# A change to a kernel

A Trainium2 kernel in Tile. Each change is traced through the code before it is run; then its result is given, and at the end why.

## The inputs

From the reference program:

~~~python
D_MODEL = 1024
BATCH = 1
SEQ = 512
DEPTH = 1
MIX_WIDTH = D_MODEL
MLSTM_WIDTH = D_MODEL // 2
MLSTM_HEADS = 4
MLSTM_HEAD_DIM = MLSTM_WIDTH // MLSTM_HEADS
CHUNK = 64
CONV_WIDTH = 4
POOL_WIDTH = MIX_WIDTH - MLSTM_WIDTH
POOL_WINDOWS = (2, 4, 8, 16)
POOL_GROUP = POOL_WIDTH // len(POOL_WINDOWS)
N_IN = 4 * MLSTM_WIDTH + 2 * MLSTM_HEADS + POOL_WIDTH
MEM_LEN = 256
XATTN_HEADS = 4
XATTN_HEAD_DIM = D_MODEL // XATTN_HEADS
N_EXPERTS = 16
N_GROUPS = 4
EXPERTS_PER_GROUP = N_EXPERTS // N_GROUPS
TOP_K = 2
D_EXPERT = D_MODEL // 4
MOE_BLOCK = 128
DEEPNORM_ALPHA = (2 * DEPTH) ** 0.25
DEEPNORM_BETA = (8 * DEPTH) ** -0.25
LN_EPS = 1e-5
GRID_W = 64
CTX_LEN = 256
N_MIXERS = 3
HY_ORDER = 2
HY_FILTER_WIDTH = 64
HY_EMB_DIM = 33
HY_INNER_MLPS = 2
HY_DECAY_TARGET = 1e-2
HY_SHORT_DECAY_PCT = 0.3
HY_LONG_DECAY_PCT = 1.5
RW_HEAD_DIM = 64
RW_HEADS = D_MODEL // RW_HEAD_DIM
RW_DECAY_LORA = max(32, int(round(1.8 * D_MODEL ** 0.5 / 32)) * 32)
RW_GN_EPS = 64e-5
def setup_inputs(seed=0):
    out = dict(first_inputs(seed))
    for name, value in second_inputs(seed + 1).items():
        if name != "x":
            out[name + "_2"] = value
    return out
def setup_inputs(seed=0):
    import zlib
    import numpy as np
    out = dict(_drawn_inputs(seed))
    spreads = {}
    factors = {'b_i': 64.0,
     'head_norm_g': 4.231,
     'router_bias': 2.877,
     'ln_moe_b': 2.857,
     'hy_b_in_2': 3.639,
     'hy_conv_b_2': 3.456,
     'hy_f_b1_2': 2.795,
     'hy_f_freq_2': 8.0,
     'hy_b_out_2': 3.732,
     'pool_scale': 3.311}
    for name, (base, spread) in spreads.items():
        noise = np.random.default_rng([zlib.crc32(name.encode()), seed]).standard_normal(out[name].shape)
        drawn = base * np.exp(spread * noise) if base else spread * noise
        out[name] = __import__('jax').numpy.asarray(drawn.astype(out[name].dtype))
    for name, factor in factors.items():
        out[name] = (out[name] * factor).astype(out[name].dtype)
    return out
~~~

## The kernel

This version passes the check below. Parts that the changes do not touch are left out, as marked.

~~~python
import math
from contextlib import contextmanager, nullcontext
import numpy as np
import concourse.bass as bass
import concourse.tile as tile
from concourse import mybir
F32 = mybir.dt.float32
F32R = mybir.dt.float32r
BF16 = mybir.dt.bfloat16
I32 = mybir.dt.int32
AF = mybir.ActivationFunctionType
ALU = mybir.AluOpType
AX = mybir.AxisListType
PSUM = bass.MemoryType.PSUM
DRAM = bass.MemoryType.DRAM
P = 128
S = 512
D = 1024
E = 16
NS = 64
CAP = 128
ALPHA = 2.0 ** 0.25
A1 = ()
DN = 4
TE = 13
A2 = (0,)
PERM = np.concatenate([np.arange(256), np.arange(511, 255, -1)])
def _cols(w, n=P):
    k, m = w.shape
    return w.reshape(k // P, P, m // n, n).transpose(2, 1, 0, 3)
def _rows(w, kk=2, n=512):
    k, m = w.shape
    return w.reshape(k // P // kk, kk, P, m // n, n).transpose(3, 0, 2, 1, 4).reshape(-1, P, kk, n)
def _pc(v):
    return v.reshape(-1, P).T
def _pad_cols(w, n):
    k, m = w.shape
    z = np.zeros((P, k // P, n), np.float32)
    z[:, :, :m] = w.reshape(k // P, P, m).transpose(1, 0, 2)
    return z
def _constants():
    c = {}
    c["ident"] = np.eye(P)
    c["tri"] = np.triu(np.ones((P, P)), 1)
    sg = np.zeros((P, 2, 4))
    sr = np.zeros((P, 16))
    for g in range(4):
        for h in range(4):
            sg[32 * g + h, 0, h] = 1
            sg[32 * g + 4 + h, 1, h] = 1
        for e in range(E):
            sr[32 * g + e, e] = 1
    c["sg"], c["sr"] = sg, sr
    sh = np.zeros((4, 4, P))
    for h in range(4):
        sh[h, h] = 1
    c["sh"] = sh
    pinv = np.zeros((P, 4, 16))
    for g, w in enumerate((2, 4, 8, 16)):
        pinv[:, g] = 1.0 / np.minimum(np.arange(1, 17), w)
    c["pinv"] = pinv
    rows, gw = S // 64, 64
    r = np.repeat(np.arange(rows), gw).astype(np.float64)
    q = np.tile(np.arange(gw), rows).astype(np.float64)
    om = 1.0 / (10000.0 ** (np.arange(256) / 256.0))
    place = np.concatenate([r == i for i in range(rows)] + [q == i for i in range(gw)] + [r >= 0]).reshape(-1, S)
    c["place"] = place[:, PERM].reshape(-1, 4, P)
    table = np.zeros((rows + gw, D))
    for n, m, o in ((rows, 0, 0), (gw, rows, 512)):
        a = np.arange(n)[:, None] * om
        table[m:m + n, o:o + 512] = np.concatenate([np.sin(a), np.cos(a)], 1)
    c["table"] = table
    j = np.arange(1, 257)
    tt = np.concatenate([j, 512 - j])
    tt[511] = 0
    f = np.linspace(1e-4, 15, 16).astype(np.float32).astype(np.float64)
    ang = f[None] * (2.0 * math.pi * tt / S)[:, None]
    c["feat"] = np.concatenate([(tt / (S - 1.0))[:, None], np.cos(ang), -np.sin(ang)], 1).T
    dl = np.abs(np.linspace(math.log(1e-2) / 1.5, math.log(1e-2) / 0.3, D))
    win = np.exp(-(tt / (S - 1.0))[:, None] * dl[None])
    win[511] = 0.0
    c["win"] = win.reshape(4, P, 2, 512).transpose(2, 1, 0, 3)
    fc = np.concatenate([np.arange(0, 512, 2), np.arange(1, 512, 2)]).astype(np.float64)
    fs = fc.copy()
# ... lines 85 to 108 left out
    eb[:, 2] = np.tile([4.0, 3.0, 2.0, 1.0], 4)
# ... lines 110 to 112 left out
def layout(i):
# ... lines 114 to 143 left out
    o["modb"] = g["mod_b_2"]
    o["wh"] = _cols(g["hy_w_in_2"][0])
    o["hbc"] = np.stack([_pc(g["hy_b_in_2"][0]), _pc(g["hy_conv_b_2"][0])]
                        + [_pc(g["hy_conv_w_2"][0, t]) for t in range(3)], 2)
    o["fw1"] = g["hy_f_w1_2"][0]
    o["fbq"] = np.stack([g["hy_f_b1_2"][0], g["hy_f_b2_2"][0, 0], g["hy_f_b2_2"][0, 1],
                         g["hy_f_freq_2"][0]], 1)
    o["fw2"] = g["hy_f_w2_2"][0].transpose(1, 0, 2)
    f3 = g["hy_f_w3_2"][0].reshape(64, 2, 2048)
    o["fw3"] = np.concatenate([f3, f3], 0)
    o["fbias"] = g["hy_f_bias_2"][0].reshape(1, 2048)
    o["who"] = _rows(g["hy_w_out_2"][0])
    o["rw2"] = _pad_cols(g["moe_router_2"][0], 32)
    w1 = g["moe_w1_2"][0].reshape(E, 8, P, 4, 512).transpose(0, 3, 2, 1, 4)
    w3 = g["moe_w3_2"][0].reshape(E, 8, P, 4, 512).transpose(0, 3, 2, 1, 4)
    o["w13"] = np.stack([w1[:, 0], w1[:, 1], w3[:, 0], w3[:, 1], w1[:, 2], w1[:, 3], w3[:, 2], w3[:, 3]], 1)
    o["w2"] = g["moe_w2_2"][0].reshape(E, 4, 4, P, D).transpose(0, 1, 3, 2, 4)
    return {k: np.ascontiguousarray(v, dtype=np.float32) for k, v in o.items()}
class Sp:
    def __init__(self, h, l):
        self.h, self.l = h, l
    def __getitem__(self, i):
        return Sp(self.h[i], self.l[i])
class Halves:
    def __init__(self, parts):
        self.parts = parts
    def __getitem__(self, i):
        return self.parts[i[1] // 4][(i[0], i[1] % 4) + tuple(i[2:])]
class Builder:
    def __init__(self, tc, T, out, dbg=None, upto=99):
        self.tc, self.nc, self.T, self.out = tc, tc.nc, T, out
        self.dbg, self.upto = dbg or {}, upto
        self.nev = 0
    def dump(self, name, ap):
        if name in self.dbg:
            self.nc.gpsimd.dma_start(self.dbg[name], ap)
    def cst(self, name, shape=None, src=None, eng=None):
        src = self.T[name] if src is None else src
        t = self.C.tile(list(src.shape) if shape is None else shape, F32, name="c_" + name, tag="c_" + name)
        (eng or self.nc.sync).dma_start(t, src)
        return t
    def mm(self, ps, a, b, first=True, last=True, skip=False):
        te = self.nc.tensor
        if isinstance(a, Sp):
            te.matmul(ps, a.h, b.h, start=first, stop=False, skip_group_check=skip)
            te.matmul(ps, a.h, b.l, start=False, stop=False, skip_group_check=skip)
            self.lastmm = te.matmul(ps, a.l, b.h, start=False, stop=last, skip_group_check=skip)
        else:
            te.matmul(ps, a, b, start=first, stop=last, skip_group_check=skip)
    def split(self, f, d, lo_eng=None, hi_eng=None):
        nc = self.nc
        if hi_eng is None:
            nc.scalar.activation(d.h, f, AF.Copy)
        else:
            hi_eng.tensor_copy(d.h, f)
        (lo_eng or nc.gpsimd).tensor_tensor(d.l, f, d.h.bitcast(F32), op=ALU.subtract)
        return d
    def evac_split(self, ps, d):
        self.evac = self.nc.scalar.activation(d.h, ps, AF.Copy)
        self.nc.vector.tensor_tensor(d.l, ps, d.h.bitcast(F32), op=ALU.subtract)
    def stage(self, src, eng=None):
        n = int(np.prod(src.shape[1:]))
        f = self.W.tile([P, 1024], F32, name="w", tag="w", bufs=self.nw)[:, :n]
        (eng or self.nc.sync).dma_start(f.rearrange("p (a b) -> p a b", b=src.shape[2]), src)
        return f
    def load_w(self, src, lo_eng=None, hi_eng=None, extra=None, eng=None, staged=None):
        f = self.stage(src, eng) if staged is None else staged
        n = f.shape[1]
        if extra is not None:
            t = extra
        else:
            self.nld += 1
            p = self.V if self.V and self.nld % 2 else self.W
            t = p.tile([P, 2, 1024], F32R, name="wh", tag="wh", bufs=3)
        r = lambda q: q[:, :n].rearrange("p (a b) -> p a b", b=src.shape[2])
        self.split(f, Sp(t[:, 0, :n], t[:, 1, :n]), lo_eng, hi_eng)
        return Sp(r(t[:, 0]), r(t[:, 1]))
    def load_f(self, src):
        return self.stage(src).rearrange("p (a b) -> p a b", b=src.shape[2])
    def psum(self, shape=None, name="ps"):
        return self.PS.tile(shape or [P, 512], F32, name=name, tag="ps", bufs=2)
    def psumt(self, name="pt"):
        return self.PS.tile([P, 512], F32, name=name, tag="pt", bufs=2)
    def psum2(self, name="pb"):
        return self.PS.tile([P, 2, 512], F32, name=name, tag="pb", bufs=2)
    def big(self, shape, dt=F32, name="A"):
        t = self.A.tile([P, 4128], dt, name=name, tag="A", bufs=self.na)
        n = int(np.prod(shape[1:]))
        v = t[:, :n]
        if len(shape) == 3:
            v = v.rearrange("p (a b) -> p a b", b=shape[2])
        elif len(shape) == 4:
            v = v.rearrange("p (a b c) -> p a b c", b=shape[2], c=shape[3])
        return v
    def bigsp(self, shape, name):
        return Sp(self.big(shape, F32R, name + "h"), self.big(shape, F32R, name + "l"))
    def wide(self, n=1024, name="wide"):
        return self.K.tile([P, 1024], F32, name=name, tag="row", bufs=self.nrow)[:, :n]
    def small(self, shape, name, dt=F32, bufs=4):
        return self.K.tile(shape, dt, name=name, tag=name, bufs=bufs)
    def work(self, n=512, dt=F32, name="wk"):
        t = self.K.tile([P, 520], dt, name=name, tag="wk", bufs=self.nwk)
        return t[:, :n]
    def rowbc(self, src_row, n=1024, eng=None):
        t = self.wide(n, "row")
        (eng or self.nc.sync).dma_start(t, src_row.to_broadcast([P, n]))
        return t
    def rsqrt(self, v, n, tag):
        y = self.small([P, n], tag + "y")
        self.lastpow = self.nc.gpsimd.tensor_tensor(y, v, self.mhalf[:, :n], op=ALU.pow)
        return y
    def ln_stats(self, r, eps):
        vec = self.nc.vector
        st = self.small([P, 2, 6], "lst")
        for h in range(2):
            vec.bn_stats(st[:, h], r[h] if isinstance(r, list) else r[:, h * 512:(h + 1) * 512])
        mv = self.small([P, 2], "lmv")
        vec.bn_aggr(mv, st.rearrange("p a b -> p (a b)"))
        ve = self.small([P, 1], "lve")
        vec.tensor_scalar(ve, mv[:, 1:2], eps, None, op0=ALU.add)
        return mv[:, 0:1], self.rsqrt(ve, 1, "l")
    def ln_stats_act(self, r, eps, junk):
        act, vec = self.nc.scalar, self.nc.vector
        s = self.small([P, 4], "lsa", bufs=2)
        act.activation(junk, r, AF.Copy, accum_out=s[:, 0:1])
        vec.tensor_scalar(s[:, 1:2], s[:, 0:1], 1.0 / D, None, op0=ALU.mult)
        vec.tensor_scalar(s[:, 2:3], s[:, 0:1], -1.0 / D, None, op0=ALU.mult)
        act.activation(junk, r, AF.Square, bias=s[:, 2:3], accum_out=s[:, 3:4])
        ve = self.small([P, 1], "lve")
        vec.tensor_scalar(ve, s[:, 3:4], 1.0 / D, eps, op0=ALU.mult, op1=ALU.add)
        return s[:, 1:2], self.rsqrt(ve, 1, "l")
    def ln_affine(self, r, eps, g, b, out=None, junk=None):
        vec = self.nc.vector
        mu, rs = self.ln_stats(r, eps) if junk is None else self.ln_stats_act(r, eps, junk)
        out = r if out is None else out
        vec.scalar_tensor_tensor(out, r, mu, g, op0=ALU.subtract, op1=ALU.mult)
        return vec.scalar_tensor_tensor(out, out, rs, b, op0=ALU.mult, op1=ALU.add)
    def ln_modulate(self, r, sc, sh, out, spread, sums=False):
        if not spread:
            return self.ln_affine(r, 1e-6, sc, sh, out=out, junk=out if sums else None)
        nc = self.nc
        mu, rs = self.ln_stats_act(r, 1e-6, out) if sums else self.ln_stats(r, 1e-6)
        nm = self.small([P, 1], "nmr")
        nc.vector.scalar_tensor_tensor(nm, mu, -1.0, rs, op0=ALU.mult, op1=ALU.mult)
        nc.scalar.activation(out, r, AF.Identity, bias=nm, scale=rs)
        nc.gpsimd.tensor_tensor(out, out, sc, op=ALU.mult)
        return nc.gpsimd.tensor_tensor(out, out, sh, op=ALU.add)
    def transpose_rows(self, src, j, d, scale=1.0):
        for h in range(2):
            ps = self.psumt()
            for k in range(4):
                c = (4 * h + k) * P
                self.turned = self.nc.tensor.transpose(ps[:, k * P:(k + 1) * P], src[:, c:c + P], self.ident)
            v = ps.rearrange("p (k t) -> p k t", t=P)
            t = slice(j * P, (j + 1) * P)
# ... lines 299 to 304 left out
    def phase(self, name):
        old = self.C
        with self.tc.tile_pool(name="ph" + name, bufs=1, side="right") as self.C:
            yield
        self.C = old
    def run(self):
        from contextlib import ExitStack
        tc, T = self.tc, self.T
        self.nw, self.nwh, self.na, self.nwk, self.nrow = 3, 6, 7, 5, 2
        with ExitStack() as st:
            self.C = st.enter_context(tc.tile_pool(name="C", bufs=1))
            self.K = st.enter_context(tc.tile_pool(name="K", bufs=2))
            self.A = st.enter_context(tc.tile_pool(name="A", bufs=1))
            self.PS = st.enter_context(tc.tile_pool(name="PS", bufs=2, space=PSUM))
            self.Z = st.enter_context(tc.tile_pool(name="Z", bufs=1))
            self.DR = st.enter_context(tc.tile_pool(name="DR", bufs=1, space=DRAM))
            self.setup()
            self.nw, self.nwf, self.V, self.nld = 3, 2, None, 0
            with ExitStack() as st:
                self.W = st.enter_context(tc.tile_pool(name="W", bufs=1))
                with self.phase("F"), tc.tile_pool(name="F", bufs=1) as self.F:
                    self.interleave((self.mixer(), 26), (self.filters(), 150))
                self.V = st.enter_context(tc.tile_pool(name="V", bufs=1))
# ... lines 328 to 355 left out
            if self.upto >= 6:
                with tc.tile_pool(name="W2", bufs=1, reuse_waits="tile") as self.W:
                    self.moe2(xr, hl, sv, af)
    def setup(self):
        nc = self.nc
        self.ident = self.cst("ident")
        self.ones = self.C.tile([P, P], F32, name="ones")
        nc.vector.memset(self.ones, 1.0)
        self.mhalf = self.C.tile([P, 4], F32, name="mhalf")
        nc.vector.memset(self.mhalf, -0.5)
        self.l1c = self.C.tile([P, 16], F32, name="l1c")
        self.hbc = self.cst("hbc")
        self.hw = self.C.tile([P, 24, 4], F32, name="hw")
    def interleave(self, *gens):
        live = [[g, 0.0, float(t)] for g, t in gens]
        while live:
            m = min(live, key=lambda q: q[1] / q[2])
            try:
                m[1] += next(m[0])
            except StopIteration:
                live.remove(m)
    def filters(self):
        nc, T = self.nc, self.T
        vec, act, pool, te = nc.vector, nc.scalar, nc.gpsimd, nc.tensor
        self.kd = self.DR.tile([2, 2, 4, P, 2, 512], F32, name="kd")
        self.kdb = self.DR.tile([2, 2, P, 512], F32, name="kdb")
# ... lines 382 to 409 left out
        ah = self.C.tile([P, 512], F32R, name="ah")
        act.activation(ah[:64], a, AF.Copy)
        vec.tensor_tensor(ah[64:], a, ah[:64].bitcast(F32), op=ALU.subtract)
        a0 = self.C.tile([64, 1], F32, name="a0")
        vec.tensor_copy(a0, a[:, 511:512])
        fkt = self.big([P, 2, 2, 1024], F32R, name="fk")
        for i in range(2):
            f = self.stage(T["fk"][:, 2 * i:2 * i + 2].rearrange("p f c k n -> p (f c) (k n)"))
            self.split(f, Sp(fkt[:, 0, i], fkt[:, 1, i]))
        v5 = lambda t: t.rearrange("p i (f c k n) -> p (i f) c k n", f=2, c=2, k=2)
        fk = Sp(v5(fkt[:, 0]), v5(fkt[:, 1]))
        kbt = self.C.tile([P, 2, 2, P], F32R, name="kb")
        kb = self.split(self.load_f(T["fkb"]), Sp(kbt[:, 0], kbt[:, 1]))
        yield 3
        fl = lambda t: t.rearrange("p a b -> p (a b)")
        for q in range(4):
            o, hf = q // 2, q % 2
            cols = slice(q * 512, (q + 1) * 512)
            bc = self.C.tile([P, 512], F32, name="bc")
            nc.sync.dma_start(bc, T["fbias"][:, cols].to_broadcast([P, 512]))
            h0 = self.C.tile([P, 512], F32, name="h0")
            for u in (1, 0):
# ... lines 432 to 440 left out
                wu = self.C.tile([P, 512], F32, name="wu", tag="fw", bufs=1)
                vec.tensor_tensor(wu, f3[:, 1], f3[:, 0], op=ALU.subtract if u else ALU.add)
                w3 = self.F.tile([P, 2, 512], F32R, name="w3", tag="w3", bufs=1)
# ... lines 444 to 460 left out
                yield 3
                if not u:
                    vec.tensor_tensor(sd[:, 0], sd[:, 0], sd[:, 1], op=ALU.max)
                    vec.tensor_tensor(sd[:, 0, 0:2], sd[:, 0, 0:2], sd[:, 0, 2:4], op=ALU.add)
# ... lines 465 to 494 left out
                if not u:
# ... lines 496 to 498 left out
                    ko = self.C.tile([P, 512], F32, name="kbo", tag="fw", bufs=1)
# ... lines 500 to 514 left out
    def ftile(self):
        return self.F.tile([P, 2, 512], F32, name="wf", tag="wf", bufs=self.nwf)
    def bigf(self, name):
        t = self.big([P, 2, 2048], F32R, name=name)
        v = lambda q: q.rearrange("p (a b c) -> p a b c", a=2, b=2)
        return Sp(v(t[:, 0]), v(t[:, 1]))
    def mixer(self):
        nc, T = self.nc, self.T
        vec, act, pool, te = nc.vector, nc.scalar, nc.gpsimd, nc.tensor
# ... lines 524 to 536 left out
        vec.tensor_scalar(hng, hng, 0.5, None, op0=ALU.mult)
# ... lines 538 to 543 left out
        mr = self.C.tile([4, 512], F32, name="mr")
        gc = self.C.tile([P, 4, 64], F32, name="gc")
        pv_ = {}
        def proj(src, name):
            w = self.load_w(src)
            p = self.psum(name=name)
            for k in range(8):
                self.mm(p, w[:, k], x[:, k], k == 0, k == 7)
            return p
# ... lines 553 to 577 left out
        def gates2(gn):
            p = self.psumt("pgt")
            for j in range(4):
                te.transpose(p[:, j * 64:(j + 1) * 64], gn[:, j * P:(j + 1) * P], self.ident[:64, :64])
            vec.tensor_copy(gc, p[:, :256].rearrange("p (j c) -> p j c", c=64))
        def proj_qk(u, h):
            p = proj(T["wqkvo"][4 * u + h], "pqk")
            z = self.work(520, name="z")
            vec.memset(z[:, 0:3], 0.0)
            act.activation(z[:, 3:515], p, AF.Copy)
            cw = conv[:, 4 * u + h]
            ac = self.work(name="ac")
            vec.tensor_scalar(ac, z[:, 0:512], cw[:, 0:1], None, op0=ALU.mult)
            for t in range(1, 4):
                vec.scalar_tensor_tensor(ac, z[:, t:t + 512], cw[:, t:t + 1], ac, op0=ALU.mult, op1=ALU.add)
            act.activation(qk[h % 2][u], ac, AF.Silu)
        def proj_v(h):
            p = proj(T["wqkvo"][8 + h], "pv")
            pv_[h] = self.work(name="vch")
            act.activation(pv_[h], p, AF.Copy)
        def proj_o(h):
            p = proj(T["wqkvo"][12 + h], "po")
            act.activation(sgt[h % 2], p, AF.Tanh, scale=0.5)
            vec.tensor_scalar(sgt[h % 2], sgt[h % 2], 1.0, hng[:, h:h + 1], op0=ALU.add, op1=ALU.mult)
        def head(h):
# ... lines 603 to 611 left out
            for i in range(4):
                n = S - i * P
                e = self.C.tile([P, n], F32, name=f"pp{i}", tag=f"pp{i}", bufs=1)
# ... lines 615 to 626 left out
            nv = self.C.tile([P, 4, 132], F32, name="nv", tag="nv", bufs=1)
# ... lines 628 to 660 left out
        def flip(m, p, s):
            for o, i in ((slice(0, 256), slice(0, 256)), (slice(256, 512), slice(511, 255, -1))):
                if len(s.shape) == 2 and s.shape[1] > 1:
                    vec.tensor_tensor(m[:, o], p[:, i], s[:, i], op=ALU.mult)
                else:
                    vec.tensor_scalar(m[:, o], p[:, i], s, None, op0=ALU.mult)
        def proj_u(g):
            p = proj(T["wu"][g], "pu")
            wnd = 2 << g
            u = self.work(name="u")
            act.activation(u, p, AF.Copy)
            s = u
            sp = 1
            while sp < wnd:
                s2 = self.work(name="s2")
                pool.tensor_tensor(s2[:, sp:], s[:, sp:], s[:, :S - sp], op=ALU.add)
                pool.tensor_copy(s2[:, :sp], s[:, :sp])
                s, sp = s2, 2 * sp
            pl = self.work(name="pl")
            vec.scalar_tensor_tensor(pl, s, 1.0 / wnd, u, op0=ALU.mult, op1=ALU.subtract)
            vec.tensor_tensor(s[:, :16], s[:, :16], pinv[:, g], op=ALU.mult)
            vec.tensor_tensor(pl[:, :16], s[:, :16], u[:, :16], op=ALU.subtract)
            pw = self.work(P, name="pw")
            nc.sync.dma_start(pw, T["pw"][:, g])
            return pw, pl
        def pool_out(g, pw, pl):
            p = self.psumt("ppm")
            self.mm(p, pw, pl)
            flip(mixed[:, 4 + g], p, psc[:, g:g + 1])
        def heads():
            for h in range(4):
                yield from head(h)
        hs, done = heads(), 0
        gn = gates()
        last = None
        for n in range(20):
            h, c = n // 4, n % 4
            if h < 4:
                (lambda: proj_v(h), lambda: proj_qk(0, h), lambda: proj_qk(1, h), lambda: proj_o(h))[c]()
            else:
                cur = (3 - c,) + proj_u(3 - c)
                if last:
                    pool_out(*last)
                last = cur
            yield 1
            if n == 1:
                gates2(gn)
            while done < 1.5 * (n + 1) - 4:
                next(hs, None)
                done += 1
                yield 0.2
        for _ in hs:
            yield 0.5
        pool_out(*last)
        self.dump("mixed", mixed)
    def mix_out(self, xr, x1):
        m, mixed = self.bigsp([P, 8, S], "mix"), self.mixed
        for j in range(4):
            t = slice(j * P, (j + 1) * P)
            self.split(mixed[:, :, t], m[:, :, t], (self.nc.vector, self.nc.gpsimd)[j % 2])
        self.proj_ln(m, self.T["wmix"], xr, 0, x1)
    def load_rows8(self, src, lo_eng=None):
        t = self.big([P, 2, 2, 1024], F32R, name="wx")
        return [[self.load_w(src[4 * n + k], lo_eng, extra=t[:, k] if n == 0 and k < 2 else None) for k in range(4)]
                for n in range(2)]
    def proj(self, a, w, j, name):
        pb = self.psum2(name)
        for n in range(2):
            for k in range(8):
                self.mm(pb[:, n], a[:, k, j * P:(j + 1) * P], w[n][k // 2][:, k % 2], k == 0, k == 7)
        return pb.rearrange("p a b -> p (a b)")
    def proj_ln(self, a, wsrc, xr, ln, d, xs=None):
        vec = self.nc.vector
        w = self.load_rows8(wsrc)
        if ln == 0:
            self.nc.sync.dma_start(xr, self.T["xr"])
        g = self.rowbc(self.T["lnr"][2 * ln:2 * ln + 1])
        b = self.rowbc(self.T["lnr"][2 * ln + 1:2 * ln + 2])
        for j in range(4):
            pb = self.proj(a, w, j, "pb")
            vec.scalar_tensor_tensor(xr[:, j], xr[:, j], ALPHA, pb, op0=ALU.mult, op1=ALU.add)
            self.last = self.ln_affine(xr[:, j], 1e-5, g, b)
            self.transpose_rows(xr[:, j], j, d)
            if xs is not None:
                self.split(xr[:, j], xs[:, j])
    def modulation(self):
        nc, T = self.nc, self.T
        vec, te = nc.vector, nc.tensor
        c = self.small([P, 8], "mc", bufs=1)
        nc.sync.dma_start(c, T["cT"])
        nc.scalar.activation(c, c, AF.Silu)
        self.md = self.DR.tile([6, 4, 256], F32, name="md")
        for i in range(6):
            acc = self.C.tile([P, D], F32, name="macc", tag="macc", bufs=1)
            for k in range(8):
                w = self.C.tile([P, D], F32, name="wm", tag="wm", bufs=2)
                nc.sync.dma_start(w, T["modw"][i, k])
                if k == 0:
                    vec.tensor_scalar(acc, w, c[:, :1], None, op0=ALU.mult)
                else:
                    vec.scalar_tensor_tensor(acc, w, c[:, k:k + 1], acc, op0=ALU.mult, op1=ALU.add)
                if k < 7:
                    yield
            b = self.wide(name="mb")[:1]
            nc.sync.dma_start(b, T["modb"][:, i * D:(i + 1) * D])
            p = self.psumt("pmd")[:, :256]
            for w, lhs in ((acc, self.ones[:, :32]), (b, self.ones[:1, :32])):
                for g in range(4):
                    te.matmul(p[32 * g:32 * g + 32], lhs, w[:, g * 256:(g + 1) * 256], start=w is acc, stop=w is b)
            r = self.work(256, name="ms")
            nc.scalar.activation(r, p, AF.Copy, bias=1.0 if i in (1, 2, 4, 5) else 0.0)
            for g in range(4):
                nc.sync.dma_start(self.md[i, g:g + 1], r[32 * g:32 * g + 1])
            yield
    def mdrow(self, i):
        return self.md[i].rearrange("g c -> (g c)")[None].to_broadcast([P, D])
    def modrow(self, i):
        return self.rowbc(self.mdrow(i))
    def attention(self, x):
        nc, T = self.nc, self.T
        vec, act, te = nc.vector, nc.scalar, nc.tensor
        mod = self.modulation()
        mt = self.big([P, 2, 2, 1024], F32R, name="mem")
        for i in range(2):
            f = self.stage(T["memT"][:, 4 * i:4 * i + 4])
            self.split(f, Sp(mt[:, 0, i], mt[:, 1, i]))
        r8 = lambda t: t.rearrange("p a (k m) -> p (a k) m", k=4)
        mem = Sp(r8(mt[:, 0]), r8(mt[:, 1]))
        kv = self.big([P, 2, 2048], name="kv")
        kT = kv[:, 0].rearrange("p (c m) -> p c m", m=256)
        vm = kv[:, 1].rearrange("p (j c) -> p j c", j=2)
        for ck in range(4):
            p = self.psum(name="pkm").rearrange("p (i m) -> p i m", i=2)
            for i in range(2):
                w = self.load_w(T["wk"][2 * ck + i])
                for k in range(8):
                    self.mm(p[:, i], w[:, k], mem[:, k], k == 0, k == 7)
# ... lines 798 to 801 left out
        for c in range(8):
            w = self.load_w(T["wq"][c])
            p = self.psum(name="pq")
            for k in range(8):
# ... lines 806 to 811 left out
        for it in range(8):
# ... lines 813 to 838 left out
            if it % 2:
                n, b = it // 4, (it // 2) % 2
                if b == 0:
                    wv = [self.load_w(T["wvv"][4 * n + kk]) for kk in range(4)]
                pv = self.psum(name="pvm")
                for k in range(8):
# ... lines 845 to 855 left out
    def moe1(self, xr, xT, xs):
        nc, T, tc = self.nc, self.T, self.tc
        vec, act, te, pool = nc.vector, nc.scalar, nc.tensor, nc.gpsimd
        sm = lambda sh, n, dt=F32: self.C.tile([P] + sh, dt, name=n)
        rw, sr, tri = self.cst("rw"), self.cst("sr"), self.cst("tri")
        gt4, eb, i128 = self.cst("gt4"), self.cst("eb"), self.cst("i128")
        rb = self.C.tile([P, 16], F32, name="rb")
# ... lines 863 to 867 left out
        self.yd = yd = self.DR.tile([E * CAP + 1, D], F32, name="yd")
# ... lines 869 to 882 left out
        vec.tensor_scalar(sc, sc, 1.0, None, op0=ALU.add)
# ... lines 884 to 901 left out
        vec.tensor_reduce(gx, gs, axis=AX.X, op=ALU.max)
        b4 = lambda a: a[:, :, None].to_broadcast([P, 4, 4])
        tt(gk, gs, b4(gx), op=ALU.is_equal)
        tt(gk, gk, eb[:, 2, :].rearrange("p (j g) -> p j g", g=4), op=ALU.mult)
        vec.tensor_reduce(gx, gk, axis=AX.X, op=ALU.max)
# ... lines 907 to 916 left out
        vec.tensor_reduce(cn, cm, axis=AX.X, op=ALU.add)
# ... lines 918 to 935 left out
        vec.tensor_reduce(gx, wt, axis=AX.X, op=ALU.add)
# ... lines 937 to 943 left out
        def rows_of(pr):
            oh = ohs[:, pr % 2].rearrange("p (j u c) -> p j u c", j=4, u=2)
            eq = tt(oh, i128[:, None, None, :].to_broadcast([P, 4, 2, CAP]),
                    sv[:, :, 2 * pr:2 * pr + 2, None].to_broadcast([P, 4, 2, CAP]), op=ALU.is_equal)
            return oh, self.big([P, 8, 2, 2 * CAP], F32R, name="xe"), pr, eq
        def gates(cur):
# ... lines 950 to 953 left out
            gr = self.C.tile([32, 256], F32, name="gr")
# ... lines 955 to 977 left out
        gather(cur, 0)
        gather(cur, 4)
        gt = gates(cur)
        ready = cur[3]
        for j in range(4):
            pool.tensor_scalar(xr[:, j], xr[:, j], ALPHA, None, op0=ALU.mult)
        over = sm([4, E], "over")
        ig = sm([2, 4], "ig", I32)
        def up(e, pair):
            xe = pair[1][:, :, :, (e % 2) * CAP:(e % 2 + 1) * CAP]
            w = []
            for i in range(4):
                with tc.issue_after(after[4 * e + i > 2].ins) if e < 2 else nullcontext():
                    w.append(self.load_w(T["wgu"][e, i], lo_eng=vec))
            p = self.psum(name="pgu")
            for k in range(8):
                self.mm(p, Sp(xe[:, k, 0], xe[:, k, 1]), w[k // 2][:, k % 2], k == 0, k == 7)
            hb = self.work(256, name="hb")
            act.activation(hb, p[:, :256], AF.Silu)
            tt(hb, hb, p[:, 256:], op=ALU.mult)
            return hb
        def turn(e, hb):
            pt = self.psum(name="pht2")
            for k in range(2):
                te.transpose(pt[:, k * P:(k + 1) * P], hb[:, k * P:(k + 1) * P], self.ident)
            ht = hts[:, e % 2].rearrange("p (a k s) -> p a k s", a=2, k=2)
            ht = Sp(ht[:, 0], ht[:, 1])
            self.evac_split(pt[:, :256].rearrange("p (k s) -> p k s", k=2), ht)
            return ht
        def down(e, ht, gate):
            t = self.big([P, 2, 2, 1024], F32R, name="wx") if e > 1 else [None] * 4
            w = [self.load_w(T["wd"][e, i], lo_eng=vec, extra=t[:, i] if e > 1 else None) for i in range(2)]
            pb = self.psum2("pye")
            for n in range(2):
                for k in range(2):
                    self.mm(pb[:, n], ht[:, k], w[k][:, 0, n * 512:(n + 1) * 512], k == 0, k == 1)
            o = self.wide(name="ye")
            act.activation(o, pb.rearrange("p a b -> p (a b)"), AF.Copy, scale=gate)
            nc.scalar.dma_start(yd[e * CAP:(e + 1) * CAP], o)
            return o
        def where():
            tr = sm([2, 4, E], "tr")
            vec.tensor_scalar(tr[:, 1], sv, float(CAP), None, op0=ALU.is_le)
            e16 = lambda r: eb[:, r][:, None].to_broadcast([P, 4, E])
            vec.scalar_tensor_tensor(tr[:, 0], sv, -1.0, e16(0), op0=ALU.add, op1=ALU.add)
            tt(tr[:, 0], tr[:, 0], tr[:, 1], op=ALU.mult)
            tt(over, wt, tr[:, 1], op=ALU.mult)
            tt(over, wt, over, op=ALU.subtract)
            sb = sm([2, 4, E], "sb")
            tt(sb[:, 0], mk, e16(1), op=ALU.mult)
            vec.tensor_reduce(gx, sb[:, 0], axis=AX.X, op=ALU.max)
            tt(sb[:, 1], sb[:, 0], gx[:, :, None].to_broadcast([P, 4, E]), op=ALU.is_equal)
            tt(sb[:, 0], mk, sb[:, 1], op=ALU.subtract)
            pk = sm([2, 4], "pk")
            for u in range(2):
                tt(sb[:, u], tr[:, 0], sb[:, u], op=ALU.mult)
            vec.tensor_reduce(pk, sb, axis=AX.X, op=ALU.add)
            vec.tensor_scalar(ig, pk, float(E * CAP), None, op0=ALU.add)
        hb = nxt = None
        after = self.last, ready
        for e in range(E + 1):
            u = e % 2
            if nxt and u == 0 and e < E:
                cur, gt, nxt = nxt, gn, None
            if e < E:
                h2 = up(e, cur)
            if e == 0:
                where()
                ov = self.big([P, 3584], name="ov")
                vec.memset(ov[:, :1], 0.0)
                pq = self.psum2("pq")
                vec.memset(pq[:, 0, :1], 0.0)
                with tc.If(nc.values_load(cint[0:1, 0:1], min_val=0, max_val=S) > CAP):
                    self.overflow(xr, xT, over, ov, pq)
            if u == 0 and e + 2 < E:
                nxt = rows_of(e // 2 + 1)
                gn = gates(nxt)
            if hb is not None:
                ht = turn(e - 1, hb)
            if nxt:
                gather(nxt, 4 * u)
            if hb is not None:
                o = down(e - 1, ht, gate)
            hb, gate = h2, gt[u]
            if e == TE:
                t = self.big([P, 5 * 512], name="table")
                place, table, three = t[:73, :512].rearrange("p (j t) -> p j t", j=4), t[:73, 512:1536], t[:65, 1536:]
                nc.gpsimd.dma_start(place, T["place"])
                nc.gpsimd.dma_start(table[:72], T["table"])
                nc.gpsimd.dma_start(table[72:73], T["lnr"][5:6])
                for i, src in enumerate((T["lnr"][4:5], self.mdrow(1)[:1], self.mdrow(0)[:1])):
                    nc.gpsimd.dma_start(three[32 * i:32 * i + 1], src)
                tables = place, table, three
        self.early = [self.load_w(T["wh"][c], vec) for c in range(2)]
        return ig, tables
    def overflow(self, xr, xT, over, ov, pq):
        nc, T = self.nc, self.T
        vec, act, te = nc.vector, nc.scalar, nc.tensor
        w = ov[:, :1024].rearrange("p (k n) -> p k n", k=2)
        wd = ov[:, 1024:3072].rearrange("p (k n) -> p k n", k=2)
        hb, ht = ov[:, 3072:3328], ov[:, 3328:3584]
        for e in range(E):
            nc.sync.dma_start(wd, T["wd"][e].rearrange("k p a n -> p (k a) n"))
            for jj in (0, 2):
                for i in range(4):
                    nc.sync.dma_start(w, T["wgu"][e, i])
                    for j in (jj, jj + 1):
                        for k in range(2):
                            self.mm(pq[:, j % 2], xT[:, 2 * i + k, j * P:(j + 1) * P], w[:, k],
                                    i + k == 0, i + k == 4)
                for j in (jj, jj + 1):
                    p = pq[:, j % 2]
                    act.activation(hb, p[:, :256], AF.Silu)
                    vec.tensor_tensor(hb, hb, p[:, 256:], op=ALU.mult)
                    vec.tensor_scalar(hb, hb, over[:, j, e:e + 1], None, op0=ALU.mult)
                    for k in range(2):
                        te.transpose(p[:, k * P:(k + 1) * P], hb[:, k * P:(k + 1) * P], self.ident)
                    act.activation(ht, p[:, :256], AF.Copy)
                    for n in range(2):
                        c = slice(n * 512, (n + 1) * 512)
                        for k in range(2):
                            self.mm(p, ht[:, k * P:(k + 1) * P], wd[:, k, c], k == 0, k == 1)
                        vec.tensor_tensor(xr[:, j, c], xr[:, j, c], p, op=ALU.add)
    def combine(self, xr, ig, tables):
        nc, T = self.nc, self.T
        vec, act, pool = nc.vector, nc.scalar, nc.gpsimd
        place, table, three = tables
        rows = self.big([P, 3, D], name="rows3")
        pe = self.big([P, 4, D], name="pe")
        one = lambda i: (self.ones[32 * i:32 * i + 1], three[32 * i:32 * i + 1], rows[:, i])
        where = lambda j: (place[:, j], table, pe[:, j])
        done = []
        def spread(a, b, o):
            p = self.psum2("prw")
            for n in range(2):
                nc.tensor.matmul(p[:, n], a, b[:, n * 512:(n + 1) * 512])
            done.append(act.activation(o, p.rearrange("p a b -> p (a b)"), AF.Copy))
        with self.tc.issue_after(self.lastmm.ins):
            for t in (one(0), where(0), one(1), one(2), where(1)):
                spread(*t)
        g, sc, sh = (rows[:, i] for i in range(3))
        ys = self.big([P, 4, D], name="ys")
        prev = None
        for j in range(4):
            for u, o in enumerate((xr, ys)):
                with self.tc.issue_after(prev.ins) if prev else nullcontext():
                    prev = pool.indirect_dma_start(
                        out=o[:, j], out_offset=None, in_=self.yd,
                        in_offset=bass.IndirectOffsetOnAxis(ap=ig[:, u, j:j + 1], axis=0),
                        compute_op=(ALU.add, ALU.bypass)[u])
        hl = self.bigsp([P, 8, S], "hl")
        def norms(j):
            vec.tensor_tensor(xr[:, j], xr[:, j], ys[:, j], op=ALU.add)
            last.append(self.ln_affine(xr[:, j], 1e-5, g, pe[:, j]))
            mo = self.wide(name="mo")
            last.append(self.ln_modulate(xr[:, j], sc, sh, mo, False))
            return mo
# ... lines 1135 to 1152 left out
    def hyena_first(self, hl, loads):
        q = [self.psum(name="phy") for _ in range(2)]
        for _ in range(2):
            t = self.psum2("phy2")
            q += [t[:, 0], t[:, 1]]
        ws, ins = self.early, [i.ins for i in (self.evac, self.lastpow)]
        fs = []
        with self.tc.issue_after(loads.ins):
            fs = [self.stage(self.T["wh"][c], self.nc.scalar) for c in range(2, 5)]
        with self.tc.issue_after(ins[0]), self.tc.issue_after(ins[1]):
            ws += [self.load_w(self.T["wh"][c], eng=self.nc.scalar, staged=f)
                   for c, f in zip(range(2, 6), fs + [None])]
        for w, p in zip(ws, q):
# ... lines 1166 to 1168 left out
    def hyena(self, hl, first):
        nc, T = self.nc, self.T
        vec, act, te, pool = nc.vector, nc.scalar, nc.tensor, nc.gpsimd
# ... lines 1172 to 1177 left out
        def rows_v(c, f):
            pt = self.psumt("pef")
            for b in range(4):
                te.transpose(pt[:, b * P:(b + 1) * P], f[:, b * P:(b + 1) * P], self.ident)
            s = slice((c % 4) * P, (c % 4 + 1) * P)
            q = eo[c // 4]
            self.evac_split(pt.rearrange("p (b c) -> p b c", b=4), Sp(q[:, 0, :, s], q[:, 1, :, s]))
        def rows_x1(c, o):
            pt = self.psumt("px1")
            for b in range(4):
                te.transpose(pt[:, b * P:(b + 1) * P], o[:, b * P:(b + 1) * P], self.ident)
            act.activation(x1T[:, :, (c - 8) * P:(c - 7) * P], pt.rearrange("p (b c) -> p b c", b=4), AF.Copy)
        def ring(pool=None):
            return (pool or self.W).tile([P, 2, 1024], F32R, name="wh", tag="wh", bufs=3)
        def const(n, f, t, a):
            v = self.split(self.stage(T[n][:, f]), Sp(t[:, 0], t[:, 1]), vec)
            r = lambda q: q.rearrange("p (b c) -> p b c", b=a)
            return Sp(r(v.h), r(v.l))
        for c in range(24):
# ... lines 1197 to 1200 left out
            else:
                if c == 20:
                    df = [const("df", f, ring(self.V), 2)
                          for f in range(2)]
                w = self.load_w(T["wh"][c], extra=ring() if c >= 20 else None)
                p = self.psum(name="phy")
                for k in range(8):
# ... lines 1208 to 1224 left out
            if c < 8:
# ... lines 1226 to 1229 left out
                tt(f[:, 256:], o[:, :256], o[:, 256:], op=ALU.subtract)
                late = lambda c=c, f=f: rows_v(c, f)
            elif c < 16:
                late = lambda c=c, o=o: rows_x1(c, o)
        t = self.big([P, 2, 2, 1024], F32R, name="di")
        di = [const("di", f, t[:, f], 4) for f in range(2)]
        src = {}
        acc = {}
        z2 = []
        wo = []
        def forward(o, hf, ft):
# ... lines 1241 to 1247 left out
            for f in range(2):
                p = (self.psum, self.psumt)[ft % 2](name=f"px{f}")
                for k in range(2):
                    self.mm(p, df[f][:, k, ft * P:(ft + 1) * P], src[o, hf][:, 2 * f + k], k == 0, k == 1)
                xs.append(p)
            t = [self.C.tile([P, 512], F32, name=f"sp{i}", tag="sp", bufs=6) for i in range(4)]
            pt = ring().rearrange("p i (a c) -> p i a c", a=2)
            for i, (a, b, op) in enumerate(((kr, ki, ALU.add), (ki, kb, ALU.subtract))):
                tt(t[2 * i], xs[i], (kr, kb)[i], op=ALU.mult)
# ... lines 1257 to 1260 left out
        def low(r):
            for i in range(2):
                tt(r[2][:, i, 1], r[i], r[2][:, i, 0].bitcast(F32), op=ALU.subtract)
            return [Sp(r[2][:, i, 0], r[2][:, i, 1]) for i in range(2)]
        def inverse(o, hf, ft, pr):
# ... lines 1266 to 1272 left out
            else:
                for c in range(4):
                    for f in range(2):
                        self.mm(a[c // 2][:, c % 2, f * 256:(f + 1) * 256], pr[f][:, c * P:(c + 1) * P],
                                di[f][:, ft], ft == 0 and f == 0, ft == 3 and f == 1, skip=True)
        def middle(hf):
            a, s = acc[0, hf], slice(hf * 512, hf * 512 + 512)
# ... lines 1280 to 1283 left out
            q = self.big([P, 2, 4, 512], F32R, name="e2")
            src[1, hf] = d = Sp(q[:, 0], q[:, 1])
            def half(b):
                p, m = slice(b, None, 2), x1T[:, b::2, s]
                tt(e[:, b], h[:, b], h[:, 2 + b], op=ALU.add)
                pool.tensor_tensor(e[:, 2 + b], h[:, b], h[:, 2 + b], op=ALU.subtract)
                tt(e[:, p], e[:, p], m, op=ALU.mult)
                pool.tensor_tensor(h[:, b], e[:, b], e[:, 2 + b], op=ALU.add)
                tt(h[:, 2 + b], e[:, b], e[:, 2 + b], op=ALU.subtract)
                self.split(h[:, p], Sp(d.h[:, p], d.l[:, p]), vec)
# ... lines 1294 to 1303 left out
            def half(c2):
                if hf:
                    y, ob = a[c2], self.work(name="ob").rearrange("p (c t) -> p c t", c=2)
                    act.activation(ob, y[:, :, 256:], AF.Copy)
                else:
                    y, ob = t[:, c2], t[:, c2, :, 256:]
                zc = self.wide(name="zc").rearrange("p (c t) -> p c t", c=2)
                tt(zc[:, :, :256], y[:, :, :256], ob, op=ALU.add)
                tt(zc[:, :, 256:], y[:, :, :256], ob, op=ALU.subtract)
                (vec if hf else pool).tensor_tensor(zc, zc, x2[:, 4 * hf + 2 * c2:4 * hf + 2 * c2 + 2], op=ALU.mult)
                self.split(zc, z2[hf][:, 2 * c2:2 * c2 + 2], vec)
            for i in range(2):
                half(i)
        for hf in range(2):
            src[0, hf] = Sp(eo[hf][:, 0], eo[hf][:, 1])
        steps = [(o, hf, ft) for o in range(2) for hf in range(2) for ft in range(4)]
        raw, prs = {}, {}
        for n in range(len(steps) + 2):
            if n in (10, 12, 14):
                if not wo:
                    t = self.big([P, 2, 2, 1024], F32R, name="wx")
                    t = [t[:, 0], t[:, 1], ring(self.V)]
                wo.append(self.load_w(T["who"][len(wo)], vec, extra=t[len(wo)]))
            if n < len(steps):
                raw[n] = forward(*steps[n])
            if 1 <= n <= len(steps):
                prs[n - 1] = low(raw.pop(n - 1))
            if n >= 2:
                o, hf, ft = steps[n - 2]
                inverse(o, hf, ft, prs.pop(n - 2))
                if ft == 3:
                    (middle, final)[o](hf)
        wo += [self.load_w(T["who"][i], vec, extra=ring((self.V, self.W)[i % 2])) for i in range(3, 8)]
        return Halves(z2), [wo[:4], wo[4:]]
    def route2(self, xr, z2, w):
        nc, T = self.nc, self.T
        vec, act, te, pool = nc.vector, nc.scalar, nc.tensor, nc.gpsimd
# ... lines 1341 to 1351 left out
        aff = self.Z.tile([P, 4, E], F32, name="aff")
        sv = self.Z.tile([P, 4, E], F32, name="sv")
        at = self.C.tile([E, 3, S], F32, name="at")
# ... lines 1355 to 1358 left out
        def product(j, k0):
            if k0 == 0:
                if j < 2:
                    pbs[j] = [(self.psum, self.psumt)[j](name="pho") for _ in range(2)]
                else:
                    t = self.psum2("pho")
                    pbs[j] = [t[:, 0], t[:, 1]]
            for n in range(2):
                for k in range(k0, k0 + 4):
                    self.mm(pbs[j][n], z2[:, k, j * P:(j + 1) * P], w[n][k // 2][:, k % 2], k == 0, k == 7)
        def norms(j):
            for n in range(2):
                c = slice(n * 512, (n + 1) * 512)
                tt(hl[:, j, c], pbs[j][n], g2[:, c], op=ALU.mult)
                tt(xr[:, j, c], xr[:, j, c], hl[:, j, c], op=ALU.add)
            self.ln_affine(xr[:, j], 1e-5, g, b, junk=hl[:, j] if j in A1 else None)
            self.ln_modulate(xr[:, j], sc, sh, hl[:, j], j < 1, j in A2)
# ... lines 1376 to 1394 left out
        def columns(j):
            pt = self.psumt("pat")[:E, :P]
            te.transpose(pt, aff[:, j], self.ident)
            if j < 2:
                act.activation(at[:, 0, j * P:(j + 1) * P], pt, AF.Copy)
            else:
                n = 768 - j * P
                vec.tensor_copy(at[:, 0, n - P:n], pt[:, ::-1])
# ... lines 1403 to 1416 left out
        m8 = self.C.tile([E, 8], F32, name="m8")
# ... lines 1418 to 1430 left out
    def moe2(self, xr, hl, sv, aff):
        nc, T, tc = self.nc, self.T, self.tc
        vec, act, te, pool = nc.vector, nc.scalar, nc.tensor, nc.gpsimd
        tt = vec.tensor_tensor
        i64 = self.W.tile([P, NS], F32, name="i64", tag="i64")
        nc.sync.dma_start(i64, T["i128"][:, :NS])
        m5 = self.W.tile([P, 512], F32, name="m5", tag="m5")
# ... lines 1438 to 1440 left out
        def last_rows():
            for i in range(2):
                p = self.psum2("prw")
                for n in range(2):
                    r = self.W.tile([P, 512], F32, name="rw", tag="xe", bufs=2)[:1]
                    nc.sync.dma_start(r, T["lnr"][8 + i:9 + i, n * 512:(n + 1) * 512])
                    te.matmul(p[:, n], self.ones[:1], r)
                act.activation(gb[i].rearrange("p (a b) -> p a b", a=2), p, AF.Copy)
        ring = [self.big([P, 2, 2048], name="ra") for _ in range(5)]
        ring += [self.W.tile([P, 2, 2048], F32, name="r", tag="r", bufs=2) for _ in range(2)]
        ring = [t[:, i] for t in ring for i in range(2)]
        ring += [self.W.tile([P, 2048], F32, name="r1", tag="r1")]
        at = [0]
        def piece(src):
            t = ring[at[0] % len(ring)].rearrange("p (a b) -> p a b", b=src.shape[2])
            at[0] += 1
            nc.sync.dma_start(t, src)
            return t
        def gather(e):
            oh = self.W.tile([P, 4, NS], F32, name="oh", tag="oh", bufs=2)
# ... lines 1461 to 1472 left out
            xe = self.W.tile([P, 2, 4, NS], F32, name="xe", tag="xe", bufs=2)
# ... lines 1474 to 1476 left out
        for e in range(E):
            ht = self.W.tile([P, 8, P], F32, name="ht", tag="ht", bufs=2)
# ... lines 1479 to 1501 left out
            ct = self.W.tile([P, 512], F32, name="ct", tag="ct", bufs=2)
# ... lines 1503 to 1515 left out
            yt = self.W.tile([P, 512], F32, name="yt", tag="yt", bufs=2)
# ... lines 1517 to 1525 left out
            for j in range(4):
                pb = pbs[j]
                if e == E - 1 and j == 3:
                    for n in range(2):
                        te.matmul(pb[n], self.ident, xr[:, 3, n * 512:(n + 1) * 512], start=True, stop=False)
                if pb is None:
                    t = self.psum2("pcb")
                    pb = [t[:, n] for n in range(2)]
# ... lines 1534 to 1546 left out
def kernel(**inputs):
# ... lines 1548 to 1551 left out
    T = {n[3:]: nc.dram_tensor(n, a.shape, F32, kind="ExternalInput").ap() for n, a in arrays.items()}
    out = nc.dram_tensor("out_0", (P, 4, D), F32, kind="ExternalOutput").ap()
# ... lines 1554 to 1561 left out
~~~

## The check

Each version is built for the chip and then run in the instruction-level simulator with its race detector on. The run must end, and the outputs must be finite and agree with the reference within bounds. A version can fail by a data race, a semaphore race, a deadlock, NaN or inf, wrong values, a read of memory that it has not written, or a refusal by the build. The simulator fills memory that was never written with NaN and refuses most reads of bytes that still belong to an earlier tile. Tile gives a tile its slot at its first write; tiles of one tag take their slots in the order in which the code first writes them, while other ready work may be reordered; a deadlock over slots is found when the kernel is built.

## Change 1, to the kernel above

~~~diff
--- before.py
+++ after.py
@@ -23,6 +23,7 @@
 A1 = ()
 DN = 4
 TE = 13
+EA = 2
 A2 = (0,)
 PERM = np.concatenate([np.arange(256), np.arange(511, 255, -1)])
 def _cols(w, n=P):
@@ -203,7 +204,11 @@
         self.nc.vector.tensor_tensor(d.l, ps, d.h.bitcast(F32), op=ALU.subtract)
     def stage(self, src, eng=None):
         n = int(np.prod(src.shape[1:]))
-        f = self.W.tile([P, 1024], F32, name="w", tag="w", bufs=self.nw)[:, :n]
+        self.ns = getattr(self, "ns", 0) + 1
+        if getattr(self, "xst", None) is not None and self.ns % 4 == 0:
+            f = self.xst.tile([P, 1024], F32, name="w", tag="wS", bufs=1)[:, :n]
+        else:
+            f = self.W.tile([P, 1024], F32, name="w", tag="w", bufs=self.nw)[:, :n]
         (eng or self.nc.sync).dma_start(f.rearrange("p (a b) -> p a b", b=src.shape[2]), src)
         return f
     def load_w(self, src, lo_eng=None, hi_eng=None, extra=None, eng=None, staged=None):
@@ -719,10 +724,12 @@
             t = slice(j * P, (j + 1) * P)
             self.split(mixed[:, :, t], m[:, :, t], (self.nc.vector, self.nc.gpsimd)[j % 2])
         self.proj_ln(m, self.T["wmix"], xr, 0, x1)
-    def load_rows8(self, src, lo_eng=None):
+    def load_rows8(self, src, lo_eng=None, early=0):
+        ring = lambda: self.W.tile([P, 2, 1024], F32R, name="wh", tag="wh", bufs=3)
+        w = [self.load_w(src[i], lo_eng, extra=ring()) for i in range(early)]
         t = self.big([P, 2, 2, 1024], F32R, name="wx")
-        return [[self.load_w(src[4 * n + k], lo_eng, extra=t[:, k] if n == 0 and k < 2 else None) for k in range(4)]
-                for n in range(2)]
+        w += [self.load_w(src[i], lo_eng, extra=t[:, i - early] if i < early + 2 else None) for i in range(early, 8)]
+        return [w[:4], w[4:]]
     def proj(self, a, w, j, name):
         pb = self.psum2(name)
         for n in range(2):
@@ -731,7 +738,7 @@
         return pb.rearrange("p a b -> p (a b)")
     def proj_ln(self, a, wsrc, xr, ln, d, xs=None):
         vec = self.nc.vector
-        w = self.load_rows8(wsrc)
+        w = self.load_rows8(wsrc, vec, 0 if ln else EA)
         if ln == 0:
             self.nc.sync.dma_start(xr, self.T["xr"])
         g = self.rowbc(self.T["lnr"][2 * ln:2 * ln + 1])
@@ -1033,6 +1040,7 @@
                 tt(sb[:, u], tr[:, 0], sb[:, u], op=ALU.mult)
             vec.tensor_reduce(pk, sb, axis=AX.X, op=ALU.add)
             vec.tensor_scalar(ig, pk, float(E * CAP), None, op0=ALU.add)
+        self.xst = self.C
         hb = nxt = None
         after = self.last, ready
         for e in range(E + 1):
@@ -1068,6 +1076,7 @@
                 for i, src in enumerate((T["lnr"][4:5], self.mdrow(1)[:1], self.mdrow(0)[:1])):
                     nc.gpsimd.dma_start(three[32 * i:32 * i + 1], src)
                 tables = place, table, three
+        self.xst = None
         self.early = [self.load_w(T["wh"][c], vec) for c in range(2)]
         return ig, tables
     def overflow(self, xr, xT, over, ov, pq):
~~~

### Trace

1. The hunks in order.
   - A module constant `EA = 2` is added.
   - `stage` counts calls in `self.ns`. While `self.xst` is set, every fourth call takes a [P,1024] F32 tile, tag "wS", bufs=1, from that pool in place of `self.W` tag "w".
   - `load_rows8` gains `early`. That many pieces go first through `extra=ring()`, with the ring in `self.W`, tag "wh", bufs=3. Then "wx" is taken from A, the next two pieces fill it, and the rest go through `load_w` with `extra=None`. The result is `[w[:4], w[4:]]`.
   - `proj_ln` passes `vec` as `lo_eng` and `0 if ln else EA`.
   - `moe1` sets `self.xst = self.C` before the expert loop and None after it.

2. `EA` and the call. `mix_out` calls `self.proj_ln(m, self.T["wmix"], xr, 0, x1)`, so ln = 0 and early = 2. A call with a nonzero ln has early = 0. The expression `vec, 0 if ln else EA` parses as two arguments, with the conditional as the second. `EA` is defined at module level, so no name is missing.

3. `stage`, names and shape. `getattr(self, "xst", None)` is safe before the attribute exists. The view is `[:, :n]` with n at most 1024 for `T["wgu"][e, i]`, as with the old tile. The DMA writes the n columns through `f.rearrange(...)` and `split` reads the same n columns, so no unwritten byte is read.

4. `stage`, slot reuse. Can a single "wS" slot stall itself? Each staged tile in `up` and `down` is read only by the split in the same `load_w`: `nc.scalar.activation(d.h, f, AF.Copy)` and then the subtraction on `vec`. Neither reader depends on a later staged tile. The next "wS" tile, four calls on, waits for those two reads, and Tile makes that wait. The `issue_after` block adds edges on one engine toward instructions traced before the loop (`after = self.last, ready`), so it adds no backward edge. This place closes on the two readers of f.

5. `stage`, pool life. `self.C` at that point is the pool from which `sm` takes `over`. `self.xst = None` comes before `self.early`, so the early hyena weights are staged in W again. The pool grows by 4 KiB per partition. A total cannot be formed, because `run` and many tiles are left out.

6. `lo_eng = vec` in `proj_ln`. The subtraction `tensor_tensor(d.l, f, d.h.bitcast(F32))` moves from GpSimd to VectorE. All three operands are in SBUF and F32-sized, so it is legal there. The vec instructions that wait on weights come before those of the j loop in trace order and depend only on ACT and DMA, unless a weight slot is missing. The slots are counted next.

7. `load_rows8` before the change. Eight pieces: pieces 0 and 1 use `extra=t[:, k]` (wx). Pieces 2 to 7 have `extra=None`, so each runs `self.nld += 1` and takes V for odd nld, W for even. Six consecutive values give three V and three W tiles of tag "wh", bufs=3. All eight remain live over the j loop, since `self.proj(a, w, j, "pb")` reads every `w[n][k // 2]` for each j. Both rings are filled exactly, 3 of 3. This also shows that V is a real pool here: with V None, six live tiles would fall on three W slots.

8. `load_rows8` after the change, early = 2.
   - i = 0 and 1: `extra=ring()`, W tiles number 1 and 2; nld is not incremented, because the branch `if extra is not None` skips it.
   - i = 2 and 3: `i < early + 2` holds, so they use t[:, 0] and t[:, 1] in wx; the indices are in bounds.
   - i = 4 to 7: extra None, four consecutive nld values, so two V and two W tiles whichever parity comes first.
   
   W now gets 2 + 2 = 4 tiles of tag "wh"; V gets 2. W has three slots. Both paths name the same pool, tag and bufs: `self.W.tile([P, 2, 1024], F32R, name="wh", tag="wh", bufs=3)` and `p.tile(..., tag="wh", bufs=3)`.

9. Can the first W tile be released before the fourth is needed? The fourth is piece 6 or 7, which is `w[1][2]` or `w[1][3]`. The first is piece 0, which is `w[0][0]`, read at k = 0, 1 with n = 0 for j = 0, 1, 2 and 3. Its release needs the matmuls of j = 3. In code order, the j = 0, n = 1, k = 4 to 7 matmuls read pieces 6 and 7 before any j = 1 matmul. So piece 6 or 7 waits for j = 3, and j = 3 stands behind the reader of that piece.

10. Could the scheduler escape by running the n = 0 halves of all four j first? `psum2` has tag "pb", bufs=2, so only j = 0 and j = 1 can hold a slot. j = 2 needs the slot of j = 0 or of j = 1, each freed after its `scalar_tensor_tensor(xr[:, j], xr[:, j], ALPHA, pb, ...)` reads both halves of pb. The n = 1 half needs pieces 6 and 7. The cycle is:
   - the hi write of the fourth W tile waits for the release of piece 0;
   - that release waits for the j = 2 and j = 3 matmuls;
   - these wait for the evacuation of j = 0 or of j = 1;
   - either evacuation waits for the matmuls reading the fourth W tile.
   
   The second and third W tiles do not help: piece 1 is read by every j in the same way, and the third W tile is itself in `w[1]`.

11. The wx allocation after two early loads only shifts when the A slot is first written. The order of pieces in `w[:4], w[4:]` matches the old nesting, so values would be right. The ln != 0 call has early = 0 and keeps 3 + 3 tiles, which fits.

12. Weighing. The "wS" tile leaves a space total that cannot be formed, a possible but unsupported refusal. The W ring needs four simultaneous live tiles on three slots, on every schedule, for either parity of nld. The forecast is a deadlock over slots, found when the kernel is built, in the first `proj_ln`.

Verdict before the run: it deadlocks (chance of passing: 3 in 100).

### Result

The version deadlocked.

~~~text
DeadlockException: Deadlock detected!
Tile pb_2196 (needed by I-2197, InstMatmult from kernel.py::189) is waiting for a slot of tag 'pb' (without tag= or offset=, a tile's tag is its name) of pool 'PS' (bufs=2); all of that tag's slots are held by pb_2046, pb_2121.
Tile wh_2038 (needed by I-2039, InstActivation from kernel.py::197) is waiting for a slot of tag 'wh' (without tag= or offset=, a tile's tag is its name) of pool 'W' (bufs=3); all of that tag's slots are held by wh_2002, wh_2007, wh_2028.
Tile w_2360 (needed by I-2361, InstDMACopy from kernel.py::212) is waiting for a slot of tag 'w' (without tag= or offset=, a tile's tag is its name) of pool 'W' (bufs=3); all of that tag's slots are held by w_2036, w_2350, w_2354.
Tile mb_2568 (needed by I-2569, InstDMACopy from kernel.py::772) is waiting for a slot of tag 'row' of pool 'K' (bufs=2); all of that tag's slots are held by row_2042, row_2044.
Tile macc_2585 (needed by I-2588, InstTensorScalarPtr from kernel.py::766) is waiting for a slot of tag 'macc' (without tag= or offset=, a tile's tag is its name) of pool 'phT' (bufs=1); all of that tag's slots are held by macc_2423.
Tile wm_2652 (needed by I-2653, InstDMACopy from kernel.py::764) is waiting for a slot of tag 'wm' (without tag= or offset=, a tile's tag is its name) of pool 'phT' (bufs=2); all of that tag's slots are held by wm_2586, wm_2649.
If the tiles on a line above must be live at the same time, raise bufs= for their tag or give some of them another tag.
  line 1563, in kernel: with tile.TileContext(nc) as tc:
~~~

## Trying a fix

Steps 8 to 10 found this fault. wh_2038 is piece 7 on W; wh_2002, wh_2007 and wh_2028 are pieces 0, 1 and 5. pb_2046 and pb_2121 are j = 0 and 1; pb_2196 is j = 2. With both early pieces kept on W, V must take three later ones.

~~~diff
--- before.py
+++ after.py
@@ -726,8 +726,13 @@
         self.proj_ln(m, self.T["wmix"], xr, 0, x1)
     def load_rows8(self, src, lo_eng=None, early=0):
-        ring = lambda: self.W.tile([P, 2, 1024], F32R, name="wh", tag="wh", bufs=3)
-        w = [self.load_w(src[i], lo_eng, extra=ring()) for i in range(early)]
+        ring = lambda p: p.tile([P, 2, 1024], F32R, name="wh", tag="wh", bufs=3)
+        w = [self.load_w(src[i], lo_eng, extra=ring(self.W)) for i in range(early)]
         t = self.big([P, 2, 2, 1024], F32R, name="wx")
-        w += [self.load_w(src[i], lo_eng, extra=t[:, i - early] if i < early + 2 else None) for i in range(early, 8)]
+        for i in range(early, 8):
+            if i < early + 2:
+                x = t[:, i - early]
+            else:
+                x = ring(self.W if i == 7 else self.V) if early else None
+            w.append(self.load_w(src[i], lo_eng, extra=x))
         return [w[:4], w[4:]]
     def proj(self, a, w, j, name):
~~~

With early = 2, W holds pieces 0, 1 and 7, V holds 4, 5 and 6, and wx holds 2 and 3: three, three and two, all live at once. The call adds nothing to nld instead of six before the change, so its later parity stays. No ring grows. The remaining risk is the 4 KiB per partition of wS, whose total cannot be formed, or a later slot fault that the first one hid. A pass is likelier than not. Chance of passing: 80 in 100.

The patched version passed the check.

The run confirms that the ring placement builds and passes with `EA = 2`, the "wS" tile and `lo_eng = vec` kept; the patched version was not run on a chip. The patch cures the fault and takes back nothing of the change. That pieces 5 and 7 went to W is read from the tile numbers, since the parity of `nld` there rests on left-out lines. The `stage` hunk was not tested alone.

## Why change 1 failed

The deciding rule comes from the message and the code: tiles of one tag and pool that are live together must not outnumber its `bufs`. Before the change, six consecutive values of `self.nld` shared out the ring pieces of `load_rows8` evenly. The early pieces skip that counter, so the alternation no longer balances the two pools.

On a chip. The build stops while the instructions are being ordered, so no program exists and nothing reaches a chip.

The trace in hindsight. The forecast was right, by the true cause. Step 8 decided it, and steps 9 and 10 supplied the cycle through `psum2`, which the message confirms. Step 5 rested on left-out lines: the space total with the "wS" tile could not be formed. The patched version keeps the `stage` and `self.xst` edits and passes, so that doubt is settled for the build. It also keeps `lo_eng = vec` in `proj_ln`, as step 6 accepted.

To carry over. When a loader assigns some pieces to a ring explicitly and leaves the rest to an alternating counter, count per pool the tiles live at once against `bufs`, for each value of the new argument. Then check whether the consumer loop's PSUM slots let it release any piece early.
